# A change to a kernel

A Trainium2 kernel in Tile. Each change is traced through the code before it is run; then its result is given, and at the end why.

## The inputs

From the reference program:

~~~python
D_MODEL = 2048
BATCH = 1
SEQ = 256
DEPTH = 2
DEC_BATCH = 8
DEC_SEQ = 8
PAST_LEN = 256
PAGE_SIZE = 128
N_MIXERS = 2
N_A_LAYERS = (DEPTH + N_MIXERS - 1) // N_MIXERS
N_B_LAYERS = DEPTH // N_MIXERS
CHUNK = 128
A_WIDTH = D_MODEL
A_GROUPS = 16
A_GROUP_DIM = A_WIDTH // A_GROUPS
N_HEADS = 16
HEAD_DIM = D_MODEL // N_HEADS
N_KV_HEADS = 4
Q_PER_KV = N_HEADS // N_KV_HEADS
IDX_HEADS = 16
IDX_DIM = 64
TOPK_MAX = 256
Q_BLOCK = 128
ROPE_THETA = 10000.0
IDX_W_SCALE = (IDX_HEADS * IDX_DIM) ** -0.5
B_Q = N_HEADS * HEAD_DIM
B_KV = N_KV_HEADS * HEAD_DIM
B_IQ = IDX_HEADS * IDX_DIM
B_PROJ = B_Q + 2 * B_KV + B_IQ + IDX_DIM + IDX_HEADS
B_SPLITS = [B_Q, B_Q + B_KV, B_Q + 2 * B_KV, B_Q + 2 * B_KV + B_IQ, B_Q + 2 * B_KV + B_IQ + IDX_DIM]
D_FF = 5632
CONV_WIDTH = 3
EPS = 1e-6
kernel_name = "hybrid_chunkgmlp_dsa_convffn_step"
~~~

The reference program's inputs, by name, type and shape:

~~~text
x_prompt: float32 [1, 256, 2048]
x_sample: float32 [8, 8, 2048]
cache_k: float32 [1, 20, 128, 4, 128]
cache_v: float32 [1, 20, 128, 4, 128]
cache_idx_k: float32 [1, 20, 128, 64]
state_ffn_conv: float32 [2, 8, 2, 11264]
page_table: int32 [8, 2]
a_norm: float32 [1, 2048]
a_w_in: float32 [1, 2048, 4096]
a_v_norm: float32 [1, 2048]
a_w_s: float32 [1, 16, 128, 128]
a_b_s: float32 [1, 16, 128]
a_w_out: float32 [1, 2048, 2048]
b_norm: float32 [1, 2048]
b_w_in: float32 [1, 2048, 4176]
b_q_norm: float32 [1, 128]
b_k_norm: float32 [1, 128]
b_w_o: float32 [1, 2048, 2048]
f_norm: float32 [2, 2048]
f_w_in: float32 [2, 2048, 11264]
f_conv_w: float32 [2, 3, 11264]
f_conv_b: float32 [2, 11264]
f_w_out: float32 [2, 5632, 2048]
~~~

## The kernel

This version passes the check below. Parts that the changes do not touch are left out, as marked.

~~~python
from contextlib import ExitStack
import concourse.bass as bass
import concourse.tile as tile
from concourse import mybir
from concourse._compat import with_exitstack
F32 = mybir.dt.float32
F32R = mybir.dt.float32r
I32 = mybir.dt.int32
AF = mybir.ActivationFunctionType
ALU = mybir.AluOpType
PSUM = bass.MemoryType.PSUM
D = 2048
NK = 16
NT = 320
SEQ = 256
NS = 64
FF = 5632
NFF = 44
EPS = 1e-6
REPL = -3.3e38
FILL = -3.0e38
NEG = -1.0e30
SCALE = 128 ** -0.5
IDXW = (16 * 64) ** -0.5
TOKW = (128, 128, 64)
MAGIC = float(0x5F3759DF)
SLOT = 0.82
BACKLOG = 3.0
AHEAD = 0.3
SLACK = 0.9
STEPS = 2
LATENCY = 0.1
PE = -1
class Task:
    def __init__(self, gen, wake, urgent, t):
        self.gen, self.wake, self.first, self.pe, self.t = gen, wake, urgent, not urgent, t
class Side:
    def __init__(self):
        self.slot = 0
        self.clock = 0.0
        self.tasks = []
        self.flags = set()
        self.load = {}
        self.cur = None
        self.banks = [0.0, 0.0]
    def side_bank(self):
        if self.banks[0] < 1e9:
            self.clock = max(self.clock, self.banks[0])
        self.banks.pop(0)
        self.banks.append(1e9)
    def add(self, gen, delay=0, urgent=False):
        self.tasks.append(Task(gen, self.slot + delay, urgent, self.cur.t if self.cur else 0.0))
    def op(self, key, t):
        c = self.cur
        if key == "pe":
            if c is None:
                return
            self.clock = max(self.clock, c.t) + t
            c.t = self.clock
            return
        free = max(self.load.get(key, 0.0), self.clock)
        if key == "dma":
            self.load[key] = free + t
            if c:
                c.t = max(c.t, free + t + 2.2)
            return
        end = max(free, c.t + LATENCY if c else 0.0) + t
        self.load[key] = end
        if c:
            c.t = end
    def full(self):
        return any(self.load.get(k, 0.0) - self.clock > BACKLOG for k in ("dve", "act"))
    def ready(self, it):
        if self.full():
            return False
        if it.pe:
            return max(it.t, self.banks[0]) <= self.clock - SLACK
        return it.t <= max(self.clock, min(self.load.get(k, 0.0) for k in ("dve", "act"))) + AHEAD
    def pump(self, force=False):
        self.slot += 1
        self.clock += SLOT
        cur, self.tasks = self.tasks, []
        keep = []
        steps = 0
        for it in cur:
            if it.wake <= self.slot and (force or it.first or (self.ready(it) and not (it.pe and steps >= STEPS))):
                self.cur = it
                steps += it.pe
                try:
                    d = next(it.gen)
                    it.wake = self.slot + max(d, 1)
                    it.first = it.first and d == 0
                    it.pe = d == PE
                    keep.append(it)
                except StopIteration:
                    pass
                self.cur = None
                self.banks = [min(b, it.t) for b in self.banks]
            else:
                keep.append(it)
        self.tasks = keep + self.tasks
    def ensure(self, flag):
        n = 0
        while flag not in self.flags:
            self.pump(n > 40)
            n += 1
            assert n < 5000, flag
    def set(self, flag):
        self.flags.add(flag)
class Engine:
    def __init__(self, engine, side, key, price):
        self.engine, self.side, self.key, self.price = engine, side, key, price
    def __getattr__(self, name):
        f = getattr(self.engine, name)
        if name == "value_load":
            return f
        def call(*a, **k):
            out = k["out"] if "out" in k else a[0]
            n = 1
            for d in out.shape[1:]:
                n *= d
            self.side.op(self.key, self.price(name, n))
            return f(*a, **k)
        return call
def pe_price(name, n):
    return max(n * 0.83, 107) * (1 if name == "transpose" else 2) / 1e3
def dve_price(name, n):
    return (n * (0.6 if name in ("tensor_copy", "tensor_scalar", "memset") else 1.04) + 90) / 1e3
def act_price(name, n):
    return (n * 0.83 + 230) / 1e3
def pool_price(name, n):
    return (n * 1.0 + 150) / 1e3
def dma_price(name, n):
    return max(0.55, n * 512 / 360e3)
@with_exitstack
def trunk(ctx: ExitStack, tc: tile.TileContext, i, o):
    nc = tc.nc
    S = Side()
# ... lines 139 to 141 left out
    dve = Engine(nc.vector, S, "dve", dve_price)
    act = Engine(nc.scalar, S, "act", act_price)
    fix = ctx.enter_context(tc.tile_pool(name="fix", bufs=1))
    rawp = ctx.enter_context(tc.tile_pool(name="rawp", bufs=3))
    splp = ctx.enter_context(tc.tile_pool(name="splp", bufs=3))
    mmp = ctx.enter_context(tc.tile_pool(name="mmp", bufs=6, space=PSUM))
    sdp = ctx.enter_context(tc.tile_pool(name="sdp", bufs=2, space=PSUM))
    xT = fix.tile([128, NK, NT], F32, name="xT")
    hh = fix.tile([128, NK, NT], F32R, name="hh")
    hl = fix.tile([128, NK, NT], F32R, name="hl")
    rh, rl, scr = [], [], []
    shared = ExitStack()
    def ring_pool():
        shared.close()
        pool_ = shared.enter_context(tc.tile_pool(name="ring", bufs=1))
        rh[:] = [pool_.tile([128, 4, NT], F32R, name=f"rh{b}") for b in range(3)]
        rl[:] = [pool_.tile([128, 4, NT], F32R, name=f"rl{b}") for b in range(3)]
    def scratch_pool():
        shared.close()
        pool_ = shared.enter_context(tc.tile_pool(name="scratch", bufs=1))
        scr[:] = [pool_.tile([128, 7680], F32, name="scr")]
    AW = 17880
    arena = fix.tile([128, AW], F32, name="arena")
    class Carve:
        def __init__(self, off):
            self.off = off
        def __call__(self, *shape):
            n = 1
            for s in shape:
                n *= s
            a = arena[:, self.off:self.off + n]
            self.off += n
            assert self.off <= AW, self.off
            if len(shape) == 2:
                return a.rearrange("p (a b) -> p a b", b=shape[1])
            if len(shape) == 3:
                return a.rearrange("p (a b c) -> p a b c", b=shape[1], c=shape[2])
            return a
    com = Carve(0)
    ident = com(128)
    ones = com(128)
    gT = com(80)
    sqr = [com(NT) for _ in range(2)]
    acc = com(NT)
    rs = com(NT)
    dg = com(3, 128)
    sm_v, sm_y, sm_t = com(12), com(12), com(12)
    base = com.off
    def wait(flag):
        while flag not in S.flags:
            yield 0
    free = {}
    def take(key, n=1):
        f = free.setdefault(key, list(range(n)))
        while not f:
            yield 0
        return f.pop(0)
    def give(key, b):
        free[key].append(b)
    bank = {}
    def evd(ps):
        S.set(("ev", bank[id(ps)]))
    def sd():
        S.side_bank()
        return sdp.tile([128, 512], F32, name="sd")
    def copy_act(out, in_):
        act.activation(out, in_, AF.Copy)
    def rsqrt(v, y, t):
        dve.tensor_scalar(t.bitcast(I32), v.bitcast(I32), 1, None, op0=ALU.arith_shift_right)
        dve.tensor_scalar(y.bitcast(I32), t.bitcast(I32), -1.0, MAGIC, op0=ALU.mult, op1=ALU.add)
        for _ in range(3):
            dve.tensor_tensor(t, y, y, op=ALU.mult)
            dve.scalar_tensor_tensor(t, t, -0.5, v, op0=ALU.mult, op1=ALU.mult)
            dve.scalar_tensor_tensor(y, t, 1.5, y, op0=ALU.add, op1=ALU.mult)
    def tok_rstd(a, n):
        ps = sd()
        for tt in range(3):
            w = TOKW[tt]
            pe.matmul(ps[0:w, tt:tt + 1], lhsT=a[:, tt * 128:tt * 128 + w], rhs=ones[:, 0:1], start=True, stop=True)
        v = sm_v[:, 0:3]
        dve.tensor_scalar(v[:, 0:2], ps[:, 0:2], 1.0 / n, EPS, op0=ALU.mult, op1=ALU.add)
        dve.tensor_scalar(v[0:64, 2:3], ps[0:64, 2:3], 1.0 / n, EPS, op0=ALU.mult, op1=ALU.add)
        rsqrt(v, sm_y[:, 0:3], sm_t[:, 0:3])
        return sm_y[:, 0:3]
    cnt = {}
    def square_acc(key, src, a):
        k = cnt.get(key, 0)
        cnt[key] = k + 1
        if k == 0:
            act.activation(a, src, AF.Square)
            return None
        b = yield from take("sq", 2)
        act.activation(sqr[b], src, AF.Square)
        return b
    def add_acc(a, b, eng=None):
        if b is not None:
            (eng or dve).tensor_tensor(a, a, sqr[b], op=ALU.add)
            give("sq", b)
    def norm_fin(st):
        r = tok_rstd(acc, D)
        for tt in range(3):
            w = TOKW[tt]
            dve.tensor_scalar(dg[0:w, tt, 0:w], ident[0:w, 0:w], r[0:w, tt:tt + 1], None, op0=ALU.mult)
        yield PE
        ps = sd()
        for tt in range(3):
            w = TOKW[tt]
            pe.matmul(ps[:, tt * 128:tt * 128 + w], lhsT=ones[0:w, :], rhs=dg[0:w, tt, 0:w], start=True, stop=True)
        dve.tensor_copy(rs, ps[:, 0:NT])
        S.set(("rs", st))
    def norm_tile(st, f, src, wait=1):
        g = gT[:, st * 16 + f:st * 16 + f + 1]
        act.activation(hh[:, f], src, AF.Copy, scale=g)
        q = yield from square_acc(("n", st), src, acc)
        yield wait
        dve.scalar_tensor_tensor(hl[:, f], src, g, hh[:, f].bitcast(F32), op0=ALU.mult, op1=ALU.subtract)
        add_acc(acc, q, pool if st == 0 else None)
        S.set(("h", st, f))
        cnt["h", st] = cnt.get(("h", st), 0) + 1
        if cnt["h", st] == NK:
            S.add(norm_fin(st), 2)
    def resid(ps, f, nxt):
        dve.tensor_tensor(xT[:, f], ps[:, 0:NT], xT[:, f], op=ALU.add)
        evd(ps)
        if nxt is None:
            return
        yield 1
        if nxt < 4:
            yield from norm_tile(nxt, f, xT[:, f])
        else:
            yield from final(f)
    groups = []
    def group(w, k0, nk, c0, ncols, rhs, done, start=None):
        groups.append(dict(w=w, k0=k0, nk=nk, c0=c0, nc=ncols, rhs=rhs, done=done, start=start))
    def rhs_x(st):
        def f(kt):
            S.ensure(("h", st, kt))
            return hh[:, kt], hl[:, kt]
        return f
    def rhs_ring(key, blks):
        def f(kt):
            S.ensure((key, kt))
            b = blks[kt // 4]
            return rh[b][:, kt % 4], rl[b][:, kt % 4]
        return f
    def split_in(blk, j, lo=0, hi=NT):
        return rh[blk][:, j, lo:hi], rl[blk][:, j, lo:hi]
    ca = Carve(base)
    v_tok = ca(3, D)
    wsT = ca(16, 128)
    wsS = ca(16, 64)
    gbc = ca(512)
    cvo = ca(512)
    ws8 = cvo[:, 0:128].rearrange("p (g t) -> p g t", t=8)
    m8x8 = cvo[:, 128:192].rearrange("p (b t) -> p b t", t=8)
    bs_flat = ca(2048)
    bs = bs_flat.rearrange("p (g t) -> p g t", t=128)
    acc2 = ca(NT)
    zt = [ca(NT) for _ in range(3)]
    vt = [ca(NT) for _ in range(3)]
    sb = [ca(NT) for _ in range(2)]
    inn = [ca(NT) for _ in range(2)]
    def x_load(f, n):
        sp.dma_start(xT[:, f:f + n], i["xT"][:, f:f + n])
        for k in range(f, f + n):
            x_time[k] = S.load["dma"] + 2.2
    x_time = {}
    def x_tile(f):
        g = gT[:, f:f + 1]
        if f > 3:
            S.cur.t = x_time[f]
            yield 1
        act.activation(hh[:, f], xT[:, f], AF.Copy, scale=g)
        dve.scalar_tensor_tensor(hl[:, f], xT[:, f], g, hh[:, f].bitcast(F32), op0=ALU.mult, op1=ALU.subtract)
        S.set(("h", 0, f))
        yield 1
        q = yield from square_acc(("n", 0), xT[:, f], acc)
        yield 1
        add_acc(acc, q, pool)
        cnt["h", 0] = cnt.get(("h", 0), 0) + 1
        if cnt["h", 0] == NK:
            S.add(norm_fin(0), 2)
    def ws_prep():
        yield from wait(("rs", 0))
        sp.dma_start(wsT, i["a_w_sT"])
        sp.dma_start(bs_flat, i["a_b_s"].rearrange("g t -> (g t)").partition_broadcast(128))
        sp.dma_start(ws8[0:64], i["a_w_s8"])
        sp.dma_start(m8x8[0:64], i["c_m8"])
        yield 1
        pool.affine_select(out=wsT, in_=wsT, pattern=[[0, 16], [1, 128]], compare_op=ALU.is_ge, fill=0.0,
                           base=0, channel_multiplier=-1)
        for b in range(8):
            dve.tensor_tensor(wsS[0:64, :, 8 * b:8 * b + 8], ws8[0:64], m8x8[0:64, b:b + 1, :].to_broadcast([64, 16, 8]),
                              op=ALU.mult)
        yield 1
        S.set("ws")
    def v_tile(f, ps):
        yield from wait(("rs", 0))
        b = yield from take("az", 3)
        z, v = zt[b], vt[b]
        dve.tensor_tensor(z, ps[:, 0:NT], rs, op=ALU.mult)
        evd(ps)
        yield 1
        act.activation(v, z, AF.Gelu_apprx_tanh)
        q = yield from square_acc("v", v, acc2)
        yield PE
        add_acc(acc2, q)
        p2 = sd()
        for tt in range(3):
            w = TOKW[tt]
            pe.transpose(p2[0:w, tt * 128:(tt + 1) * 128], v[:, tt * 128:tt * 128 + w], ident)
        copy_act(v_tok[:, 0:2, f * 128:(f + 1) * 128], p2[:, 0:256].rearrange("p (a b) -> p a b", b=128))
        copy_act(v_tok[0:64, 2, f * 128:(f + 1) * 128], p2[0:64, 256:384])
        give("az", b)
        cnt["vd"] = cnt.get("vd", 0) + 1
        if cnt["vd"] == 16:
            S.add(v_norm(), 2)
    def v_norm():
        r = tok_rstd(acc2, D)
        yield 1
        for tt in range(3):
            w = TOKW[tt]
            for hf in range(2):
                a = v_tok[0:w, tt, hf * 1024:(hf + 1) * 1024]
                dve.tensor_scalar(a, a, r[0:w, tt:tt + 1], None, op0=ALU.mult)
            yield 1
        S.set("vtok")
        for k in range(4):
            c = slice(512 * k, 512 * k + 512)
            sp.dma_start(gbc[0:64], i["a_v_norm"][0, c].partition_broadcast(64))
            yield 1
            dve.tensor_tensor(cvo[0:64], v_tok[0:64, 2, c], gbc[0:64], op=ALU.mult)
            yield 1
            sp.dma_start(o["new_chunk_v_sample"][:, c], cvo[0:64])
            yield 1
        S.set("cv")
    def u_tile(f, ps):
        yield from wait("vtok")
        yield from wait("ws")
        b = yield from take("az", 3)
        e = yield from take("as", 2)
        z, u, s, n = zt[b], vt[b], sb[e], inn[e]
        gv = gT[:, 64 + f:65 + f]
        dve.tensor_tensor(z, ps[:, 0:NT], rs, op=ALU.mult)
        evd(ps)
        p2 = sd()
        for cch in range(2):
            pe.matmul(p2[:, cch * 128:(cch + 1) * 128], lhsT=v_tok[:, cch, f * 128:(f + 1) * 128], rhs=wsT[:, f, :],
                      start=True, stop=True)
        pe.matmul(p2[:, 256:320], lhsT=v_tok[0:64, 2, f * 128:(f + 1) * 128], rhs=wsS[0:64, f, :], start=True, stop=True)
        yield 1
        act.activation(u, z, AF.Gelu_apprx_tanh)
        dve.scalar_tensor_tensor(s[:, 0:256].rearrange("p (c t) -> p c t", t=128),
                                 p2[:, 0:256].rearrange("p (c t) -> p c t", t=128), gv,
                                 bs[:, f:f + 1, :].to_broadcast([128, 2, 128]), op0=ALU.mult, op1=ALU.add)
        dve.scalar_tensor_tensor(s[:, 256:320].rearrange("p (b t) -> p b t", t=8),
                                 p2[:, 256:320].rearrange("p (b t) -> p b t", t=8), gv,
                                 bs[:, f:f + 1, 0:8].to_broadcast([128, 8, 8]), op0=ALU.mult, op1=ALU.add)
        yield 1
        dve.tensor_tensor(n, u, s, op=ALU.mult)
        h, l = split_in(f // 4 % 3, f % 4)
        act.activation(h, n, AF.Copy)
        yield 1
        dve.tensor_tensor(l, n, h.bitcast(F32), op=ALU.subtract)
        give("az", b)
        give("as", e)
        S.set(("us", f))
    def a_start():
        S.add(ws_prep(), 2)
    for q in range(4):
        group(i["a_w_in"], 0, 16, 2048 + 512 * q, 512, rhs_x(0), lambda c, ps, q=q: v_tile(4 * q + c, ps),
              start=a_start if q == 0 else None)
    def a_up(q):
        group(i["a_w_in"], 0, 16, 512 * q, 512, rhs_x(0), lambda c, ps: u_tile(4 * q + c, ps))
    def a_down(k0, nk):
        def rhs(kt):
            f = k0 + kt
            S.ensure(("us", f))
            return rh[f // 4 % 3][:, f % 4], rl[f // 4 % 3][:, f % 4]
        for q in range(4):
            group(i["a_w_out"], k0, nk, 512 * q, 512, rhs,
                  lambda c, ps, q=q: resid(ps, 4 * q + c, 1 if k0 + nk == 16 else None))
    for q in range(3):
        a_up(q)
    a_down(0, 8)
    a_up(3)
    a_down(8, 4)
    a_down(12, 4)
# ... lines 430 to 437 left out
    def f_prep(l):
        sp.dma_start(cwT, i["f_convT"][l])
        sp.dma_start(stT, i["stateT"][l])
        for a in aext:
            dve.memset(a, 0.0)
        yield 1
        S.set(("fprep", l))
    def conv_out(l):
        sp.dma_start(o["new_convT"][l], coll)
        yield 1
        S.set(("convout", l))
    def ff_tile(l, t, c, ps, blk):
        yield from wait(("rs", 1 + 2 * l))
        yield from wait(("fprep", l))
        a, cv = aext[c], cb[c]
        if ("ft", l, c) in cnt:
            yield from wait(("ft", l, cnt["ft", l, c]))
        cnt["ft", l, c] = t
        pool.tensor_copy(a[:, 258:338].rearrange("p (b t) -> p b t", t=10)[:, :, 0:2],
                         stT[:, :, t].rearrange("p (b j) -> p b j", j=2))
        dve.tensor_tensor(a[:, 2:258], ps[:, 0:256], rs[:, 0:256], op=ALU.mult)
        dve.tensor_tensor(a[:, 258:338].rearrange("p (b t) -> p b t", t=10)[:, :, 2:10],
                          ps[:, 256:320].rearrange("p (b t) -> p b t", t=8),
                          rs[:, 256:320].rearrange("p (b t) -> p b t", t=8), op=ALU.mult)
        evd(ps)
        yield 1
        act.activation(cv, a[:, 2:338], AF.Identity, scale=cwT[:, 2, t:t + 1], bias=cwT[:, 3, t:t + 1])
        pool.tensor_copy(coll[:, :, t].rearrange("p (s j) -> p s j", j=2),
                         a[:, 256:346].rearrange("p (s t) -> p s t", t=10)[:, :, 0:2])
# ... lines 467 to 470 left out
        if t < NFF:
            act.activation(sg[c], cv, AF.Silu)
            S.set(("ft", l, t))
            return
        t -= NFF
        b = yield from take("fin", 3)
        n = fin[b]
        dve.tensor_tensor(n[:, 0:256], sg[c][:, 0:256], cv[:, 0:256], op=ALU.mult)
# ... lines 479 to 483 left out
        h, lo = split_in(blk, c)
        act.activation(h, n, AF.Copy)
        yield 1
        dve.tensor_tensor(lo, n, h.bitcast(F32), op=ALU.subtract)
        give("fin", b)
        S.set((("ff", l), t))
        cnt["ff", l] = cnt.get(("ff", l), 0) + 1
        if cnt["ff", l] == NFF:
            S.add(conv_out(l), 2)
    def final(f):
        sp.dma_start(o["yT"][:, f], xT[:, f])
        yield 1
    def f_start(l):
        if l == 0:
            S.ensure("cv")
        S.add(f_prep(l), 3)
    def b_start():
        S.ensure(("convout", 0))
        scratch_pool()
        S.add(b_prep(), 1)
    def ffn(l):
        st = 1 + 2 * l
        chunks = ((0, 1), (2, 3, 4), (5, 6, 7), (8, 9, 10))
        def up(q, half, n):
            group(i["f_w_in"][l], 0, 16, FF * half + 512 * q, 512, rhs_x(st),
                  lambda c, ps: ff_tile(l, NFF * half + 4 * q + c, c, ps, n),
                  start=(lambda: f_start(l)) if q == 0 and half == 0 else None)
        def down(ch):
            def rhs(kt):
                S.ensure((("ff", l), 4 * ch[0] + kt))
                return rh[kt // 4][:, kt % 4], rl[kt // 4][:, kt % 4]
            nxt = (2 + 2 * l) if ch[-1] == 10 else None
            for q in range(4):
                group(i["f_w_out"][l], 4 * ch[0], 4 * len(ch), 512 * q, 512, rhs,
                      lambda c, ps, q=q: resid(ps, 4 * q + c, nxt))
        prev = None
        for ch in chunks:
            for n, q in enumerate(ch):
                up(q, 0, n)
                if n == 0 and prev:
# ... lines 524 to 530 left out
    V = cB(3, 512)
    MM = cB(384)
# ... lines 533 to 544 left out
    qS = [cB(2, 128) for _ in range(2)]
    phase = cB.off
    cI = Carve(phase)
    ikT = cI(NT)
# ... lines 549 to 560 left out
    m8, m8s = cI(8), cI(8)
    def scratch(off, b, n):
        a = scr[0][:, off:off + b * n]
        return a.rearrange("p (a b) -> p a b", b=b) if n > 1 else a
    iqT = lambda k: scratch(1024 * k, 256, 4)
    iqS = lambda: scratch(2048, 64, 8)
    rlu = lambda: scratch(3584, 512, 2)
    ikcT = lambda k: scratch(4608 + 512 * k, 512, 1)
    cA = Carve(phase)
    KTs = [cA(1024) for _ in range(2)]
    Vr = cA(8, 128)
    Sx = [cA(384) for _ in range(3)]
    PT = [cA(384) for _ in range(3)]
# ... lines 574 to 577 left out
    def fold(g):
        sp.dma_start(rC, i["c_rope"][:, :, 0:128])
        sp.dma_start(rS, i["c_rope"][:, :, 128:256])
        sp.dma_start(gq, g.partition_broadcast(128))
        yield 1
        dve.tensor_tensor(rC, rC, gq[:, None, :].to_broadcast([128, 3, 128]), op=ALU.mult)
        for a, b in ((0, 64), (64, 0)):
            dve.tensor_tensor(rS[:, :, a:a + 64], rS[:, :, a:a + 64], gq[:, None, b:b + 64].to_broadcast([128, 3, 64]),
                              op=ALU.mult)
# ... lines 587 to 599 left out
    def rope(src, y, p, n, half, C, Sn):
        d = 2 * half
        sv = src.rearrange("p (h d) -> p h d", d=d)
        yv = y[0:p, 0:n * d].rearrange("p (h d) -> p h d", d=d)
        tv = t2[0:p, 0:n * d].rearrange("p (h d) -> p h d", d=d)
        dve.tensor_tensor(tv[:, :, 0:half], sv[:, :, half:d], Sn[:, None, 0:half].to_broadcast([p, n, half]), op=ALU.mult)
        dve.tensor_tensor(tv[:, :, half:d], sv[:, :, 0:half], Sn[:, None, half:d].to_broadcast([p, n, half]), op=ALU.mult)
        dve.tensor_tensor(yv, sv, C[:, None, :].to_broadcast([p, n, d]), op=ALU.mult)
        dve.tensor_tensor(yv, yv, tv, op=ALU.add)
    def to_tok(tt):
        w = TOKW[tt]
        ps = sd()
        for c in range(4):
            pe.transpose(ps[0:w, c * 128:(c + 1) * 128], tB[c][:, tt * 128:tt * 128 + w], ident)
        return ps
    def to_feat(y, tt):
        w = TOKW[tt]
        ps = sd()
        for c in range(4):
            pe.transpose(ps[:, c * 128:c * 128 + w], y[0:w, c * 128:(c + 1) * 128], ident[0:w, 0:w])
        return ps
    def b_tile(kind, gi, c, ps):
        yield from wait(("rs", 2))
        if c == 0:
            yield from take("tB")
# ... lines 625 to 649 left out
        for tt in range(3):
# ... lines 651 to 671 left out
    def v_group(gi):
        yield from take("tok")
        for tt in range(3):
            w = TOKW[tt]
            ps = to_tok(tt)
            if tt == 2:
                give("tB", 0)
            copy_act(V[0:w, tt], ps[0:w, :])
            yield 1
            sp.dma_start(o["new_v_sample"] if tt == 2 else o["new_v_prompt"][tt * 128:(tt + 1) * 128], V[0:w, tt])
        give("tok", 0)
        S.set("v")
    def qk_group(gi):
        isk = gi < 0
        yield from wait("gk" if isk else "gq")
        if gi > 1:
            yield from wait((("o", gi - 2), 0))
# ... lines 689 to 694 left out
        for tt in range(3):
# ... lines 696 to 728 left out
    def ik_tile(c, ps):
        yield from wait(("rs", 2))
        yield from wait("bprep")
        z = ikT
# ... lines 733 to 735 left out
        p2 = sd()
        for tt in range(3):
# ... lines 738 to 741 left out
        for tt in range(3):
# ... lines 743 to 748 left out
        p2 = sd()
        for tt in range(3):
# ... lines 751 to 754 left out
        p2 = sd()
# ... lines 756 to 759 left out
        p2 = sd()
# ... lines 761 to 766 left out
    def topk(w, m, rounds, rest):
        for r in range(rounds):
            dve.max(out=m, in_=w)
            dve.match_replace(out=w, in_to_replace=m, in_values=w, imm_value=REPL)
            if r % 2:
                yield 1
        if rest:
            dve.max(out=m, in_=w)
            dve.memset(m[:, rest:8], REPL)
            dve.match_replace(out=w, in_to_replace=m, in_values=w, imm_value=REPL)
    def index_prompt():
        yield from wait("ik")
        first = {0: True, 1: True}
        def accum(q, h, src):
            d = sc[:, 0:128] if q == 0 else sc[:, 128:384]
            base_ = d
            if first[q]:
                base_ = CM[:, 128:256] if q == 0 else CM
                first[q] = False
            dve.scalar_tensor_tensor(d, src, iw[:, q, h:h + 1], base_, op0=ALU.mult, op1=ALU.add)
# ... lines 787 to 807 left out
    def index_cache():
        for pr in range(4):
            for j in range(4):
                src = i["cache_ikT"][bass.ds(pages[4 * pr + j], 1)].rearrange("a d t -> (a d) t")
                sp.dma_start(ikcT(pr)[:, j * 128:(j + 1) * 128], src)
            yield 1
        S.set("ikc")
# ... lines 815 to 846 left out
    def index_done():
        yield from wait("mm")
        yield from wait("sm")
        ring_pool()
        S.set("idx")
        for gi in range(4):
            for hf in range(2):
                S.add(attn_sample(gi, hf), 1)
# ... lines 855 to 860 left out
        ps = sd()
# ... lines 862 to 875 left out
        ps = sd()
# ... lines 877 to 881 left out
        ps = sd()
# ... lines 883 to 890 left out
    def done_o(gi):
        cnt["o", gi] = cnt.get(("o", gi), 0) + 1
        if cnt["o", gi] == 6:
            for j in range(4):
                S.set((("o", gi), j))
    def attn_sample(gi, hf):
        vc = slice(gi * 128, gi * 128 + 128)
        kb = yield from take("KT", 2)
        KT = KTs[kb]
        for j in range(8):
            sp.dma_start(KT[:, j * 128:(j + 1) * 128], i["cache_kT"][bass.ds(pages[8 * hf + j], 1), vc, :].rearrange("a d t -> (a d) t"))
        yield from take("Vr")
        t = S.cur.t
        for j in range(8):
            sp.dma_start(Vr[:, j], i["cache_v"][bass.ds(pages[8 * hf + j], 1), :, vc].rearrange("a p d -> (a p) d"))
        tv, S.cur.t = S.cur.t, t
        yield from wait(("q", gi))
        b = yield from take("attn", 3)
        yield PE
        s, pt, m, n, e = Sx[b][:, 0:NT], PT[b], mx[b][:, 0:1], nb[b][:, 0:1], sme[b][:, 0:1]
        q = qS[gi % 2][:, hf]
        ps = sd()
        for c in range(4):
            pe.matmul(ps[32 * c:32 * c + 32, 0:256], lhsT=q[:, 32 * c:32 * c + 32], rhs=KT[:, c * 256:(c + 1) * 256],
                      start=True, stop=True)
        pe.matmul(ps[:, 256:320], lhsT=q, rhs=kT[:, gi, 256:320], start=True, stop=True)
        give("KT", kb)
        dve.tensor_tensor_reduce(out=s, in0=ps[:, 0:NT], in1=Mrep[:, hf], scale=1.0, scalar=FILL, op0=ALU.add, op1=ALU.max,
                                 accum_out=m)
        dve.tensor_scalar(n, m, -SCALE, None, op0=ALU.mult)
        yield 1
        act.activation(s, s, AF.Exp, bias=n, scale=SCALE, accum_out=e)
        yield 1
        dve.reciprocal(e, e)
        dve.tensor_scalar(s, s, e, None, op0=ALU.mult)
        yield PE
        ps = sd()
        pe.transpose(ps[:, 0:128], s[:, 0:128], ident)
        pe.transpose(ps[:, 128:256], s[:, 128:256], ident)
        pe.transpose(ps[0:64, 256:384], s[:, 256:320], ident)
        copy_act(pt[:, 0:256], ps[:, 0:256])
        copy_act(pt[0:64, 256:384], ps[0:64, 256:384])
        S.cur.t = max(S.cur.t, tv)
        yield PE
        yield from wait("v")
        ps = sd()
        pe.matmul(ps[:, 0:128], lhsT=V[0:64, 2, vc], rhs=pt[0:64, 256:384], start=True, stop=False)
        for c in range(4):
            for pg in range(2):
                pe.matmul(ps[:, 32 * c:32 * c + 32], lhsT=Vr[:, 2 * c + pg], rhs=pt[:, pg * 128 + 32 * c:pg * 128 + 32 * c + 32],
                          start=False, stop=(c == 3 and pg == 1))
        give("Vr", 0)
        pv = ps[:, 0:128].rearrange("p (b g t) -> p g b t", g=4, t=8)
        h = rh[gi % 3][:, :, 256 + 32 * hf:288 + 32 * hf].rearrange("p g (b t) -> p g b t", t=8)
        l = rl[gi % 3][:, :, 256 + 32 * hf:288 + 32 * hf].rearrange("p g (b t) -> p g b t", t=8)
        act.activation(h, pv, AF.Copy)
        dve.tensor_tensor(l, pv, h.bitcast(F32), op=ALU.subtract)
        give("attn", b)
        done_o(gi)
    W = i["b_w_in"]
    group(W, 0, 16, 3072, 512, rhs_x(2), lambda c, ps: b_tile("iq", 0, c, ps), start=b_start)
    group(W, 0, 16, 4048, 128, rhs_x(2), ik_tile)
    group(W, 0, 16, 3584, 512, rhs_x(2), lambda c, ps: b_tile("iq", 1, c, ps))
    group(W, 0, 16, 2048, 512, rhs_x(2), lambda c, ps: b_tile("k", -1, c, ps))
    group(W, 0, 16, 2560, 512, rhs_x(2), lambda c, ps: b_tile("v", 0, c, ps))
    def qg(gi):
        group(W, 0, 16, 512 * gi, 512, rhs_x(2), lambda c, ps: b_tile("q", gi, c, ps))
    def og(gi):
        for q in range(4):
            group(i["b_w_o"], 4 * gi, 4, 512 * q, 512, rhs_ring(("o", gi), (gi % 3,)),
                  lambda c, ps, q=q: resid(ps, 4 * q + c, 3 if gi == 3 else None))
    for f, a in ((qg, 0), (qg, 1), (qg, 2), (og, 0), (qg, 3), (og, 1), (og, 2), (og, 3)):
        f(a)
    ffn(1)
    units, halves = [], []
    for gi, g in enumerate(groups):
        ku = 2048 // g["nc"]
        for u in range(0, g["nk"], ku):
            units.append((gi, u, ku))
            for j in range(2):
                halves.append((gi, u, ku, j, len(units) - 1))
    raw, spl = {}, {}
    def dma(n, cuts=None):
        if n >= len(units):
            return
        gi, u, ku = units[n]
        cuts = cuts or ((0, ku),)
        g = groups[gi]
        if n not in raw:
            raw[n] = rawp.tile([128, 2048], F32, name="raw")
        r0 = (g["k0"] + u) * 128
        dst = raw[n].rearrange("p (k c) -> p k c", c=g["nc"])
        for a, b in cuts:
            sp.dma_start(dst[:, a:b], g["w"][r0 + a * 128:r0 + b * 128, g["c0"]:g["c0"] + g["nc"]].rearrange("(k p) c -> p k c", p=128))
    def split(n):
        if n >= len(halves):
            return
        j, un = halves[n][3:]
        h = splp.tile([128, 1024], F32R, name="wh")
        l = splp.tile([128, 1024], F32R, name="wl")
        nc_ = groups[halves[n][0]]["nc"]
        src = raw[un].rearrange("p (k c) -> p k c", c=nc_)
        if un == 0:
            src = src[:, 2 * j:2 * j + 2, :]
        elif nc_ == 512:
            src = src[:, :, 256 * j:256 * j + 256]
        else:
            src = src[:, 8 * j:8 * j + 8, :]
        w = src.shape[2]
        h = h.rearrange("p (k c) -> p k c", c=w)
        l = l.rearrange("p (k c) -> p k c", c=w)
        S.cur = Task(None, 0, True, 0.0)
        if un == 0:
            for k in range(2):
                S.ensure(("h", 0, 2 * j + k))
                act.activation(h[:, k], src[:, k], AF.Copy)
                dve.tensor_tensor(l[:, k], src[:, k], h[:, k].bitcast(F32), op=ALU.subtract)
        else:
            act.activation(h, src, AF.Copy)
            dve.tensor_tensor(l, src, h.bitcast(F32), op=ALU.subtract)
        S.cur = None
        spl[n] = (h, l)
        if j == 1:
            raw.pop(un)
            dma(un + 3)
    ring_pool()
    pool.memset(ones, 1.0)
    sp.dma_start(gT, i["gT"])
    x_load(0, 1)
    dma(0, ((0, 1),))
    x_load(1, 1)
    dma(0, ((1, 2),))
    x_load(2, 2)
    dma(0, ((2, 3),))
    dma(0, ((3, 4),))
    x_load(4, 4)
    dma(1)
    x_load(8, 4)
    dma(2)
    x_load(12, 4)
    sp.dma_start(ident, i["c_ident"])
    dve.memset(sm_v, 1.0)
    act.activation(sm_y[:, 0:1], ones[:, 0:1], AF.Gelu_apprx_tanh)
    ps = sd()
    for _ in range(5):
        pe.matmul(ps[:, 0:128], lhsT=ones, rhs=ones, start=True, stop=True)
    for f in range(16):
        S.add(x_tile(f))
    split(0)
    split(1)
    nbank = 0
    for n, (gi, u, ku, j, un) in enumerate(halves):
        g = groups[gi]
        split(n + 2)
        if u == 0 and j == 0:
            if g["start"]:
                g["start"]()
            g["ps"] = [None] * (g["nc"] // 128)
        h, l = spl.pop(n)
        if un == 0:
            todo = [(c, c, kk, 2 * j + kk) for kk in range(2) for c in range(4)]
        elif g["nc"] == 512:
            todo = [(2 * j + e, e, kk, u + kk) for e in range(2) for kk in range(4)]
        else:
            todo = [(0, 0, kk, u + 8 * j + kk) for kk in range(8)]
        for m, (c, e, kk, kt) in enumerate(todo):
            if kt == 0:
                if nbank >= 6:
                    S.ensure(("ev", nbank - 6))
                g["ps"][c] = mmp.tile([128, 512], F32, name="mm")
                bank[id(g["ps"][c])] = nbank
                nbank += 1
            xh, xl = g["rhs"](kt)
            wh = h[:, kk, e * 128:e * 128 + 128]
            wl = l[:, kk, e * 128:e * 128 + 128]
            out = g["ps"][c][:, 0:NT]
            last = kt == g["nk"] - 1
            pe.matmul(out, lhsT=wh, rhs=xh, start=(kt == 0), stop=False)
            pe.matmul(out, lhsT=wh, rhs=xl, start=False, stop=False)
            pe.matmul(out, lhsT=wl, rhs=xh, start=False, stop=last)
            if last:
                S.add(g["done"](c, g["ps"][c]), urgent=True)
            if m % 2:
                S.pump()
    while S.tasks:
        S.pump()
    shared.close()
def _constants():
    import numpy as np
    def table(d, w):
        half = d // 2
        inv = (10000.0 ** (-np.arange(half) * (2.0 / d))).astype(np.float32)
        p = np.arange(128)
        pos = np.stack([p, 128 + p, 256 + p % 8], 1).astype(np.float32)
        ang = (pos[:, :, None] * inv[None, None, :]).astype(np.float32)
        c, s = np.cos(ang), np.sin(ang)
        return np.concatenate([c, c], -1), np.concatenate([-s, s], -1)
# ... lines 1088 to 1105 left out
def kernel(**inputs):
# ... lines 1107 to 1110 left out
    a = {
        "xT": np.concatenate([v["x_prompt"].reshape(SEQ, D), v["x_sample"].reshape(NS, D)]).reshape(NT, NK, 128).transpose(2, 1, 0),
        "cache_kT": v["cache_k"].reshape(-1, 128, 512).transpose(0, 2, 1),
        "cache_v": v["cache_v"].reshape(-1, 128, 512),
        "cache_ikT": np.tile(v["cache_idx_k"].reshape(-1, 128, 64).transpose(0, 2, 1), (1, 2, 1)),
        "stateT": v["state_ffn_conv"].reshape(2, 16, 88, 128).transpose(0, 3, 1, 2),
        "page_table": v["page_table"].reshape(1, 16),
        "gT": np.concatenate([v["a_norm"], v["f_norm"][0:1], v["b_norm"], v["f_norm"][1:2], v["a_v_norm"]]).reshape(80, 128).T,
        "a_w_in": v["a_w_in"][0],
        "a_v_norm": v["a_v_norm"],
        "a_w_sT": v["a_w_s"][0].transpose(2, 0, 1),
        "a_w_s8": np.tile(v["a_w_s"][0][:, 0:8, 0:8].transpose(2, 0, 1), (8, 1, 1)),
# ... lines 1123 to 1134 left out
    outs = {
        "yT": (128, NK, NT),
        "new_k_prompt": (SEQ, 512),
        "new_v_prompt": (SEQ, 512),
        "new_idx_k_prompt": (SEQ, 64),
        "new_k_sample": (NS, 512),
        "new_v_sample": (NS, 512),
# ... lines 1142 to 1144 left out
    }
    nc = bacc.Bacc("TRN2", target_bir_lowering=False, num_devices=1)
    ins = {k: nc.dram_tensor(k, x.shape, mybir.dt.from_np(x.dtype), kind="ExternalInput").ap() for k, x in a.items()}
    res = {k: nc.dram_tensor("out_" + k, s, F32, kind="ExternalOutput").ap() for k, s in outs.items()}
    with tile.TileContext(nc) as tc:
        with tc.manual_schedule():
            trunk(tc, ins, res)
# ... lines 1152 to 1155 left out
    return (
        y[0:SEQ].reshape(1, SEQ, D),
        y[SEQ:].reshape(8, 8, D),
        r["new_k_prompt"].reshape(1, 1, 2, 128, 4, 128),
        r["new_v_prompt"].reshape(1, 1, 2, 128, 4, 128),
# ... lines 1161 to 1169 left out
~~~

## The check

Each version is built for the chip and then run in the instruction-level simulator with its race detector on. The run must end, and the outputs must be finite and agree with the reference within bounds. A version can fail by a data race, a semaphore race, a deadlock, NaN or inf, wrong values, a read of memory that it has not written, or a refusal by the build. The simulator fills memory that was never written with NaN and refuses most reads of bytes that still belong to an earlier tile. Tile gives a tile its slot at its first write; tiles of one tag take their slots in the order in which the code first writes them, while other ready work may be reordered; a deadlock over slots is found when the kernel is built.

## Change 1, to the kernel above

~~~diff
--- before.py
+++ after.py
@@ -76,9 +76,9 @@
         if it.pe:
             return max(it.t, self.banks[0]) <= self.clock - SLACK
         return it.t <= max(self.clock, min(self.load.get(k, 0.0) for k in ("dve", "act"))) + AHEAD
-    def pump(self, force=False):
+    def pump(self, force=False, dt=SLOT):
         self.slot += 1
-        self.clock += SLOT
+        self.clock += dt
         cur, self.tasks = self.tasks, []
         keep = []
         steps = 0
@@ -149,13 +149,18 @@
     xT = fix.tile([128, NK, NT], F32, name="xT")
     hh = fix.tile([128, NK, NT], F32R, name="hh")
     hl = fix.tile([128, NK, NT], F32R, name="hl")
-    rh, rl, scr = [], [], []
+    rh, rl, scr, hs = [], [], [], []
     shared = ExitStack()
     def ring_pool():
         shared.close()
+        hs.clear()
         pool_ = shared.enter_context(tc.tile_pool(name="ring", bufs=1))
         rh[:] = [pool_.tile([128, 4, NT], F32R, name=f"rh{b}") for b in range(3)]
         rl[:] = [pool_.tile([128, 4, NT], F32R, name=f"rl{b}") for b in range(3)]
+    def pairs_pool():
+        shared.close()
+        pool_ = shared.enter_context(tc.tile_pool(name="pairs", bufs=1))
+        hs[:] = [pool_.tile([128, NK, 128], F32R, name="hs")]
     def scratch_pool():
         shared.close()
         pool_ = shared.enter_context(tc.tile_pool(name="scratch", bufs=1))
@@ -184,6 +189,7 @@
     sqr = [com(NT) for _ in range(2)]
     acc = com(NT)
     rs = com(NT)
+    rT = com(3)
     dg = com(3, 128)
     sm_v, sm_y, sm_t = com(12), com(12), com(12)
     base = com.off
@@ -213,7 +219,7 @@
             dve.tensor_tensor(t, y, y, op=ALU.mult)
             dve.scalar_tensor_tensor(t, t, -0.5, v, op0=ALU.mult, op1=ALU.mult)
             dve.scalar_tensor_tensor(y, t, 1.5, y, op0=ALU.add, op1=ALU.mult)
-    def tok_rstd(a, n):
+    def tok_rstd(a, n, y):
         ps = sd()
         for tt in range(3):
             w = TOKW[tt]
@@ -221,8 +227,7 @@
         v = sm_v[:, 0:3]
         dve.tensor_scalar(v[:, 0:2], ps[:, 0:2], 1.0 / n, EPS, op0=ALU.mult, op1=ALU.add)
         dve.tensor_scalar(v[0:64, 2:3], ps[0:64, 2:3], 1.0 / n, EPS, op0=ALU.mult, op1=ALU.add)
-        rsqrt(v, sm_y[:, 0:3], sm_t[:, 0:3])
-        return sm_y[:, 0:3]
+        rsqrt(v, y, sm_t[:, 0:3])
     cnt = {}
     def square_acc(key, src, a):
         k = cnt.get(key, 0)
@@ -238,7 +243,8 @@
             (eng or dve).tensor_tensor(a, a, sqr[b], op=ALU.add)
             give("sq", b)
     def norm_fin(st):
-        r = tok_rstd(acc, D)
+        tok_rstd(acc, D, rT)
+        r = rT
         for tt in range(3):
             w = TOKW[tt]
             dve.tensor_scalar(dg[0:w, tt, 0:w], ident[0:w, 0:w], r[0:w, tt:tt + 1], None, op0=ALU.mult)
@@ -260,6 +266,10 @@
         cnt["h", st] = cnt.get(("h", st), 0) + 1
         if cnt["h", st] == NK:
             S.add(norm_fin(st), 2)
+    def fold_s(ps, out):
+        copy_act(out, ps[64:128])
+        dve.tensor_tensor(out, out, ps[0:64], op=ALU.add)
+        evd(ps)
     def resid(ps, f, nxt):
         dve.tensor_tensor(xT[:, f], ps[:, 0:NT], xT[:, f], op=ALU.add)
         evd(ps)
@@ -272,17 +282,19 @@
             yield from final(f)
     groups = []
     def group(w, k0, nk, c0, ncols, rhs, done, start=None):
-        groups.append(dict(w=w, k0=k0, nk=nk, c0=c0, nc=ncols, rhs=rhs, done=done, start=start))
+        groups.append(dict(w=w, k0=k0, nk=nk, c0=c0, nc=ncols, rhs=rhs, done=done, start=start, wide=False))
+    def wide(w, k0, nk, c0, rhs, done, start=None):
+        groups.append(dict(w=w, k0=k0, nk=nk, c0=c0, nc=512, rhs=rhs, done=done, start=start, wide=True))
     def rhs_x(st):
         def f(kt):
             S.ensure(("h", st, kt))
-            return hh[:, kt], hl[:, kt]
+            return hh[:, kt], hl[:, kt], hs[0][:, kt] if hs else None
         return f
     def rhs_ring(key, blks):
         def f(kt):
             S.ensure((key, kt))
             b = blks[kt // 4]
-            return rh[b][:, kt % 4], rl[b][:, kt % 4]
+            return rh[b][:, kt % 4], rl[b][:, kt % 4], None
         return f
     def split_in(blk, j, lo=0, hi=NT):
         return rh[blk][:, j, lo:hi], rl[blk][:, j, lo:hi]
@@ -296,7 +308,9 @@
     m8x8 = cvo[:, 128:192].rearrange("p (b t) -> p b t", t=8)
     bs_flat = ca(2048)
     bs = bs_flat.rearrange("p (g t) -> p g t", t=128)
-    acc2 = ca(NT)
+    vsq = ca(3, 4)
+    vrT = ca(3)
+    junk = arena[:, ca.off + 1920:ca.off + 2432]
     zt = [ca(NT) for _ in range(3)]
     vt = [ca(NT) for _ in range(3)]
     sb = [ca(NT) for _ in range(2)]
@@ -313,6 +327,8 @@
             yield 1
         act.activation(hh[:, f], xT[:, f], AF.Copy, scale=g)
         dve.scalar_tensor_tensor(hl[:, f], xT[:, f], g, hh[:, f].bitcast(F32), op0=ALU.mult, op1=ALU.subtract)
+        copy_act(hs[0][:, f, 0:64], hh[:, f, SEQ:NT].bitcast(F32))
+        copy_act(hs[0][:, f, 64:128], hl[:, f, SEQ:NT].bitcast(F32))
         S.set(("h", 0, f))
         yield 1
         q = yield from square_acc(("n", 0), xT[:, f], acc)
@@ -335,35 +351,34 @@
                               op=ALU.mult)
         yield 1
         S.set("ws")
-    def v_tile(f, ps):
+    def v_out(q, tt, ps):
         yield from wait(("rs", 0))
-        b = yield from take("az", 3)
-        z, v = zt[b], vt[b]
-        dve.tensor_tensor(z, ps[:, 0:NT], rs, op=ALU.mult)
-        evd(ps)
-        yield 1
-        act.activation(v, z, AF.Gelu_apprx_tanh)
-        q = yield from square_acc("v", v, acc2)
-        yield PE
-        add_acc(acc2, q)
-        p2 = sd()
-        for tt in range(3):
-            w = TOKW[tt]
-            pe.transpose(p2[0:w, tt * 128:(tt + 1) * 128], v[:, tt * 128:tt * 128 + w], ident)
-        copy_act(v_tok[:, 0:2, f * 128:(f + 1) * 128], p2[:, 0:256].rearrange("p (a b) -> p a b", b=128))
-        copy_act(v_tok[0:64, 2, f * 128:(f + 1) * 128], p2[0:64, 256:384])
-        give("az", b)
+        w = TOKW[tt]
+        v, a = v_tok[0:w, tt, 512 * q:512 * q + 512], vsq[0:w, tt, q:q + 1]
+        if tt == 2:
+            fold_s(ps, v)
+            yield 1
+            act.activation(v, v, AF.Gelu_apprx_tanh, scale=rT[0:w, tt:tt + 1])
+        else:
+            act.activation(v, ps, AF.Gelu_apprx_tanh, scale=rT[0:w, tt:tt + 1])
+            evd(ps)
+        yield 1
+        act.activation(junk[0:w], v, AF.Square, accum_out=a)
         cnt["vd"] = cnt.get("vd", 0) + 1
-        if cnt["vd"] == 16:
+        if cnt["vd"] == 12:
             S.add(v_norm(), 2)
     def v_norm():
-        r = tok_rstd(acc2, D)
+        v = sm_v[:, 0:3]
+        dve.tensor_tensor(vsq[:, :, 0:2], vsq[:, :, 0:2], vsq[:, :, 2:4], op=ALU.add)
+        dve.tensor_tensor(v, vsq[:, :, 0], vsq[:, :, 1], op=ALU.add)
+        dve.tensor_scalar(v, v, 1.0 / D, EPS, op0=ALU.mult, op1=ALU.add)
+        rsqrt(v, vrT, sm_t[:, 0:3])
         yield 1
         for tt in range(3):
             w = TOKW[tt]
             for hf in range(2):
                 a = v_tok[0:w, tt, hf * 1024:(hf + 1) * 1024]
-                dve.tensor_scalar(a, a, r[0:w, tt:tt + 1], None, op0=ALU.mult)
+                dve.tensor_scalar(a, a, vrT[0:w, tt:tt + 1], None, op0=ALU.mult)
             yield 1
         S.set("vtok")
         for k in range(4):
@@ -409,15 +424,16 @@
     def a_start():
         S.add(ws_prep(), 2)
     for q in range(4):
-        group(i["a_w_in"], 0, 16, 2048 + 512 * q, 512, rhs_x(0), lambda c, ps, q=q: v_tile(4 * q + c, ps),
-              start=a_start if q == 0 else None)
+        wide(i["a_w_in"], 0, 16, 2048 + 512 * q, rhs_x(0), lambda tt, ps, q=q: v_out(q, tt, ps),
+             start=a_start if q == 0 else None)
     def a_up(q):
-        group(i["a_w_in"], 0, 16, 512 * q, 512, rhs_x(0), lambda c, ps: u_tile(4 * q + c, ps))
+        group(i["a_w_in"], 0, 16, 512 * q, 512, rhs_x(0), lambda c, ps: u_tile(4 * q + c, ps),
+              start=ring_pool if q == 0 else None)
     def a_down(k0, nk):
         def rhs(kt):
             f = k0 + kt
             S.ensure(("us", f))
-            return rh[f // 4 % 3][:, f % 4], rl[f // 4 % 3][:, f % 4]
+            return rh[f // 4 % 3][:, f % 4], rl[f // 4 % 3][:, f % 4], None
         for q in range(4):
             group(i["a_w_out"], k0, nk, 512 * q, 512, rhs,
                   lambda c, ps, q=q: resid(ps, 4 * q + c, 1 if k0 + nk == 16 else None))
@@ -511,7 +527,7 @@
         def down(ch):
             def rhs(kt):
                 S.ensure((("ff", l), 4 * ch[0] + kt))
-                return rh[kt // 4][:, kt % 4], rl[kt // 4][:, kt % 4]
+                return rh[kt // 4][:, kt % 4], rl[kt // 4][:, kt % 4], None
             nxt = (2 + 2 * l) if ch[-1] == 10 else None
             for q in range(4):
                 group(i["f_w_out"][l], 4 * ch[0], 4 * len(ch), 512 * q, 512, rhs,
@@ -990,7 +1006,7 @@
         l = splp.tile([128, 1024], F32R, name="wl")
         nc_ = groups[halves[n][0]]["nc"]
         src = raw[un].rearrange("p (k c) -> p k c", c=nc_)
-        if un == 0:
+        if groups[halves[n][0]]["wide"]:
             src = src[:, 2 * j:2 * j + 2, :]
         elif nc_ == 512:
             src = src[:, :, 256 * j:256 * j + 256]
@@ -1013,7 +1029,7 @@
         if j == 1:
             raw.pop(un)
             dma(un + 3)
-    ring_pool()
+    pairs_pool()
     pool.memset(ones, 1.0)
     sp.dma_start(gT, i["gT"])
     x_load(0, 1)
@@ -1038,39 +1054,57 @@
         S.add(x_tile(f))
     split(0)
     split(1)
-    nbank = 0
+    banks = [0]
+    def new_bank():
+        n = banks[0]
+        if n >= 6:
+            S.ensure(("ev", n - 6))
+        t = mmp.tile([128, 512], F32, name="mm")
+        bank[id(t)] = n
+        banks[0] += 1
+        return t
     for n, (gi, u, ku, j, un) in enumerate(halves):
         g = groups[gi]
         split(n + 2)
         if u == 0 and j == 0:
             if g["start"]:
                 g["start"]()
-            g["ps"] = [None] * (g["nc"] // 128)
+            g["ps"] = {}
         h, l = spl.pop(n)
-        if un == 0:
-            todo = [(c, c, kk, 2 * j + kk) for kk in range(2) for c in range(4)]
+        if g["wide"]:
+            todo = [(tt, tt, kk, u + 2 * j + kk) for tt in range(3) for kk in range(2)]
         elif g["nc"] == 512:
             todo = [(2 * j + e, e, kk, u + kk) for e in range(2) for kk in range(4)]
         else:
             todo = [(0, 0, kk, u + 8 * j + kk) for kk in range(8)]
         for m, (c, e, kk, kt) in enumerate(todo):
             if kt == 0:
-                if nbank >= 6:
-                    S.ensure(("ev", nbank - 6))
-                g["ps"][c] = mmp.tile([128, 512], F32, name="mm")
-                bank[id(g["ps"][c])] = nbank
-                nbank += 1
-            xh, xl = g["rhs"](kt)
-            wh = h[:, kk, e * 128:e * 128 + 128]
-            wl = l[:, kk, e * 128:e * 128 + 128]
-            out = g["ps"][c][:, 0:NT]
-            last = kt == g["nk"] - 1
-            pe.matmul(out, lhsT=wh, rhs=xh, start=(kt == 0), stop=False)
-            pe.matmul(out, lhsT=wh, rhs=xl, start=False, stop=False)
-            pe.matmul(out, lhsT=wl, rhs=xh, start=False, stop=last)
+                g["ps"][c] = new_bank()
+            out = g["ps"][c]
+            xh, xl, xs = g["rhs"](kt)
+            first, last = kt == 0, kt == g["nk"] - 1
+            if g["wide"]:
+                wh, wl = h[:, kk], l[:, kk]
+                if c < 2:
+                    t = slice(128 * c, 128 * c + 128)
+                    pe.matmul(out, lhsT=xh[:, t], rhs=wh, start=first, stop=False)
+                    pe.matmul(out, lhsT=xl[:, t], rhs=wh, start=False, stop=False)
+                    pe.matmul(out, lhsT=xh[:, t], rhs=wl, start=False, stop=last)
+                else:
+                    pe.matmul(out, lhsT=xs, rhs=wh, start=first, stop=False)
+                    pe.matmul(out, lhsT=xs, rhs=wl, start=False, stop=last)
+            else:
+                wh = h[:, kk, e * 128:e * 128 + 128]
+                wl = l[:, kk, e * 128:e * 128 + 128]
+                out = out[:, 0:NT]
+                pe.matmul(out, lhsT=wh, rhs=xh, start=first, stop=False)
+                pe.matmul(out, lhsT=wh, rhs=xl, start=False, stop=False)
+                pe.matmul(out, lhsT=wl, rhs=xh, start=False, stop=last)
             if last:
                 S.add(g["done"](c, g["ps"][c]), urgent=True)
-            if m % 2:
+            if g["wide"]:
+                S.pump(dt=0.7 if c < 2 else 0.45)
+            elif m % 2:
                 S.pump()
     while S.tasks:
         S.pump()
~~~

### Trace

1. The hunks in the diff's order.
   - `pump` takes `dt`: host-side clock only.
   - `hs` and `pairs_pool`: one F32R tile [128,16,128], 8192 B per partition; `ring_pool` also clears `hs`.
   - `rT = com(3)`: later arena offsets in `com` and `base` move by 3 words.
   - `tok_rstd` takes `y`; `norm_fin` uses `rT`.
   - `fold_s`: ACT copy of PSUM rows 64..127 to SBUF rows 0..63, then a DVE add.
   - `wide` groups and a third item from each `rhs`.
   - `acc2` gives way to `vsq` (3,4), `vrT` (3) and `junk`, an arena alias.
   - `x_tile` fills `hs`.
   - `v_tile` becomes `v_out`; `v_norm` works from `vsq`.
   - `a_up(0)` starts with `ring_pool`.
   - `split` chooses its slice by `wide`.
   - `new_bank`, and a new matmul loop for wide groups.

2. Arena offsets. `com` is 128+128+80+640+320+320+3+384+36 = 2039 words. Phase A adds `v_tok` 6144 to 8183, `wsT` 10231, `wsS` 11255, `gbc` 11767, `cvo` 12279, `bs_flat` 14327, `vsq` 14339, `vrT` 14342. `junk` is then 16262..16774. `zt` ends at 15302, `vt` at 16262, `sb` at 16902, `inn` at 17542, below 17880. So `junk` covers `sb[0]` and part of `sb[1]`. Can `u_tile` write `sb` while a square still writes `junk`? `u_tile` begins with `wait("vtok")`, set after all 12 squares are emitted, and both are accesses of the one tile `arena`, which Tile orders. The FFN and B phases start 3 words later; their carving is partly left out, so that total cannot be formed. Nothing is concluded from it.

3. `hs`: who writes each byte before PE reads it? `copy_act(hs[0][:, f, 0:64], ...)` and `copy_act(hs[0][:, f, 64:128], ...)` precede `S.set(("h", 0, f))`. `rhs_x(0)` ensures that flag for each kt. For f=0, 7 and 15 all 128 columns are written. Source columns 256..320 are 64 wide. The ACT output is F32R and its source is an F32 view of already split values.

4. Pool exchange. `pairs_pool()` runs before x tiles are queued. At the first `a_up` group, u=0 and j=0, `g["start"]()` calls `ring_pool`. By then the loop has emitted every matmul of the four wide groups, including the last with `lhsT=xs`, and all x tiles have passed. `hs.clear()` makes later `rhs_x` yield None. The first `rh` write is in `u_tile`, emitted later, so the release of `pairs` has all its readers recorded. Size is not a concern: 8192 B against the ring's 6·4·320·4 = 30720 B.

5. Wide loop by hand. `ku` = 2048/512 = 4. Half j=0 of u=0 gives kt 0,1; j=1 gives 2,3; u=12, j=1 gives 14,15. `split` cuts `src[:, 2*j:2*j+2, :]`, so h is [128,2,512], and `kk` 0..1 indexes it. For unit 0 the inner branch ensures h 0..3. `todo` runs tt 0,1,2 with two kk each. At kt=0 each tt gets one bank, first True; at kt=15 the last matmul stops it. Output is 512 fp32 = 2048 B, one bank, and only one accumulation group lives in each, so no start flag clears another's bits.

6. Banks. Groups 0..3 take banks 0..11. Bank 6, the first of group 2, ensures ("ev", 0). That comes from `v_out` tt=0 of group 0, which waits only for ("rs", 0). `norm_fin(0)` needs 16 x tiles, all already ensured by kt=15 of group 0. No circular wait exists. `evd` is called once on each branch: directly for tt 0 and 1, inside `fold_s` for tt 2.

7. Arithmetic of tt=2. Rows 0..63 hold xhᵀ(wh+wl), rows 64..127 hold xlᵀ(wh+wl); `fold_s` adds them, giving the sample product plus the tiny xl·wl term. The start partitions are 64 and 0, both quadrant starts. The DVE add has one PSUM input, within the rule of the Trainium skill's PSUM page of at most one. GELU with `scale=rT[0:w, tt:tt+1]` multiplies token rows by that token's rstd, equal to the former multiply by `rs`. `rT` is written in `norm_fin(0)` before ("rs", 0) is set. Rows 64..127 of its third column derive from the memset of `sm_v`, hence defined.

8. `vsq`: which partitions are written? The only writer is `act.activation(junk[0:w], v, AF.Square, accum_out=a)` with `a = vsq[0:w, tt, q:q + 1]`. For tt=0 and 1, w=128: q=0..3 fill all rows. For tt=2, w=64: rows 0..63 only, for q=0,1,2,3. No memset names `vsq`.

9. Is `vsq[64:128, 2, :]` written under another name first? The words are 14335..14338. `bs_flat` ends at 14327. `zt` begins at 14342. The com area ends at 2039. Start-up memsets cover `ones` and `sm_v`, and the `ident` and `gT` loads lie in com. FFN and B regions that alias these words are entered only after phase A. So these 64 rows × 4 words are untouched when `v_norm` begins.

10. Does `v_norm` read them? `dve.tensor_tensor(vsq[:, :, 0:2], vsq[:, :, 0:2], vsq[:, :, 2:4], op=ALU.add)` takes all 128 partitions and all three tt. It reads rows 64..127 of tt=2, columns 0..3, never written. The trigger is certain: `cnt["vd"] == 12` is reached once, after 4·3 outputs, on every schedule.

11. Where would the value go if the read were tolerated? The simulator's fill is NaN. The next add puts it in `sm_v[64:128, 2]`, and `rsqrt` carries it into `vrT[64:128, 2]`. The scaling uses `vrT[0:w, tt:tt+1]` with w=64, so outputs would not receive it. The old `tok_rstd` wrote only `v[0:64, 2:3]`, leaving the 1.0 from `dve.memset(sm_v, 1.0)`; that protection is lost, since `sm_v` is now a destination of all 128 rows. `norm_fin(1)` would then process NaN rows in column 2 also, with its consumers again cut to 64 rows.

12. Remaining places. `tok_rstd` keeps its two PSUM slices and both callers' writes match. `a_down`, `down` and `rhs_ring` return three items, matching `xh, xl, xs = g["rhs"](kt)`. Narrow groups slice `out[:, 0:NT]` as before. `g["ps"] = {}` is indexed only after `new_bank`.

13. Weighing. Banks, pool exchange, dimensions and flags hold. The unknown B carve total stays open and is not counted. The fault met first and on every schedule is the full-partition read of `vsq`, whose tt=2 rows 64..127 nobody wrote. It would surface as a read of unwritten memory, or as the NaN fill on the way; the cause is the former. The forecast is a failure there.

Verdict before the run: it reads memory that it has not written, or goes out of bounds (chance of passing: 12 in 100).

### Result

The version read memory that it had not written, or went out of bounds.

~~~text
RuntimeError: Attempt to read data for sbuf tensor arena_75 (id: 9) accessed memory that's partially uninitialized
~~~

## Trying a fix

Steps 8 to 10 found it: the message's `arena_75 (id: 9)` is the tile `arena`, and "partially uninitialized" fits `vsq[64:128, 2, :]` in the first add of `v_norm`. A repair must give those rows a finite positive value; a start-up memset beside that of `sm_v` suffices.

~~~diff
--- before.py
+++ after.py
@@ -1047,4 +1047,5 @@
     sp.dma_start(ident, i["c_ident"])
     dve.memset(sm_v, 1.0)
+    dve.memset(vsq[64:128, 2, :], 1.0)
     act.activation(sm_y[:, 0:1], ones[:, 0:1], AF.Gelu_apprx_tanh)
     ps = sd()
~~~

The memset fills the 64 rows by 4 words that no accumulator output reaches. The adds then give 4.0 there, so `sm_v` and `vrT` stay finite and positive in those rows, and later norms inherit defined values. The slice starts at partition 64 and takes no new space. What remains is a fault hidden behind this stop, in the ring exchange or the sample fold, which the trace found sound. Chance of passing: 86 in 100.

The patched version passed the check.

The run confirms that the named rows were the fault; the patched version was not run on a chip. The patch cures it: every row that the first add reads is now written. It adds one small DVE memset at start-up. By the printed code the memset changes no value that an output takes; it only makes the read defined. "must give those rows a finite positive value" is too strong: 0.0 would do too, since `EPS` is added before `rsqrt`. Alternatively, the adds in `v_norm` could be cut to rows 0 to 63 for tt=2. Neither was run.

## Why change 1 failed

The deciding rule is the checker's: every byte that a DVE instruction such as this add reads must have been written, whether or not its result is used. Before the change, the preset 1.0 in the upper rows of `sm_v` met it.

On a chip the padding rows would likely do no harm (not run): the Trainium skill's VectorE page makes each partition lane independent, and the printed consumers take only `[0:w]`.

The trace in hindsight. Steps 8 to 10 decided it, and the arena offsets recount correctly. Step 12 is false in "both callers' writes match": in the printed code `tok_rstd` has one caller left, `norm_fin`, since `v_norm` now works from `vsq`. Step 8's "The only writer" holds only up to `v_norm`, whose first add also writes `vsq[:, :, 0:2]`; that add is the failing read, so the conclusion stands. Step 2 left the later carve total open because its lines are left out; the patched version's pass shows that it fits the build. That pass also closes, in the simulator only, the doubts over the pool exchange, the banks and the reuse of `sb` by `junk`.

To carry over. When per-tile statistics written on `[0:w]` rows replace a buffer whose padding rows were preset, check that each full-partition read of the new buffer finds the short tile's remaining rows written, or cut the read to the written rows.
